# A change to a kernel

A Trainium2 kernel in Tile. Each change is traced through the code before it is run; then its result is given, and at the end why.

## The inputs

From the reference program:

~~~python
D_MODEL = 2048
BATCH = 1
SEQ = 256
DEPTH = 1
MEM_LEN = 256
MIX_W = D_MODEL
LRU_W = MIX_W // 4
LRU_BLOCKS = 4
LRU_CONV = 4
LRU_C = 8.0
ML_W = 3 * MIX_W // 8
ML_HEADS = 4
ML_DH = ML_W // ML_HEADS
ML_QKV_BLOCK = 4
ML_CONV = 4
ML_CHUNK = 128
MO_W = MIX_W - LRU_W - ML_W
MO_HEADS = 6
MO_DH = MO_W // MO_HEADS
MOBA_BLOCK = 256
MOBA_TOPK = 3
MOBA_Q_CHUNK = 16
XA_HEADS = 4
XA_DH = 128
XA_W = XA_HEADS * XA_DH
RMS_EPS = 1e-6
LN_EPS = 1e-5
NEG_INF = -1e30
SPLIT_SIZES = (LRU_W, LRU_W, ML_W, ML_W, ML_W, ML_HEADS, ML_HEADS, MO_W, MO_W, MO_W, MO_W)
IN_COLS = sum(SPLIT_SIZES)
SPLIT_POINTS = tuple(int(v) for v in np.cumsum(SPLIT_SIZES)[:-1])
kernel_name = "hybrid_lru_mlstm_moba_block"
~~~

The reference program's inputs, by name, type and shape:

~~~text
x: float32 [1, 256, 2048]
mem: float32 [1, 256, 2048]
mix_norm_g: float32 [1, 2048]
w_in: float32 [1, 2048, 6408]
lru_conv_w: float32 [1, 4, 512]
lru_conv_b: float32 [1, 512]
lru_wa: float32 [1, 4, 128, 128]
lru_ba: float32 [1, 512]
lru_wx: float32 [1, 4, 128, 128]
lru_bx: float32 [1, 512]
lru_lambda: float32 [1, 512]
ml_conv_w: float32 [1, 4, 768]
ml_conv_b: float32 [1, 768]
ml_wq: float32 [1, 192, 4, 4]
ml_wk: float32 [1, 192, 4, 4]
ml_wv: float32 [1, 192, 4, 4]
ml_bi: float32 [1, 4]
ml_bf: float32 [1, 4]
ml_norm_g: float32 [1, 768]
w_out: float32 [1, 2048, 2048]
xa_norm_g: float32 [1, 2048]
mem_norm_g: float32 [1, 2048]
xa_wq: float32 [1, 2048, 512]
xa_wkv: float32 [1, 2048, 1024]
xa_wo: float32 [1, 512, 2048]
final_norm_g: float32 [2048]
~~~

## The kernel

This version passes the check below.

~~~python
from collections import deque
from contextlib import ExitStack
import concourse.bass as bass
import concourse.tile as tile
from concourse import mybir
from concourse._compat import with_exitstack
from concourse.masks import make_identity
F32 = mybir.dt.float32
F32R = mybir.dt.float32r
AF = mybir.ActivationFunctionType
OP = mybir.AluOpType
AX = mybir.AxisListType
PSUM = bass.MemoryType.PSUM
T = 256
D = 2048
NK = D // 128
ML_DH = 192
RMS_EPS = 1e-6
LN_EPS = 1e-5
SLOPES = [0.25, 0.0625, 0.015625, 0.00390625, 0.5, 0.125]
DH_SCALE = 128 ** -0.5
ML_SCALE = ML_DH ** -0.5
O_LX, O_LZ, O_U, O_O, O_Z, O_IF, O_Q, O_K, O_V, O_MZ = (
    0, 512, 1024, 1792, 2560, 3328, 3336, 4104, 4872, 5640)
def _cols(*starts):
    return [(s, 128) for s in starts]
def _t(off, *tiles):
    return [off + 128 * i for i in tiles]
GROUPS = [
    ("lx", "w_in", "W", "x", _cols(*_t(O_LX, 0, 1, 2, 3))),
    ("u0", "w_in", "W", "x", _cols(*_t(O_U, 0, 1, 2, 3))),
    ("u1", "w_in", "W", "x", _cols(*_t(O_U, 4, 5), *_t(O_LZ, 0, 1))),
    ("o0", "w_in", "X", "x", [(O_O, 384), (O_IF, 8)]),
    ("o1", "w_in", "X", "x", [(O_O + 384, 384)]),
    ("q0", "w_in", "W", "x", _cols(*_t(O_LZ, 2, 3), *_t(O_Q, 0, 1))),
    ("q1", "w_in", "W", "x", _cols(*_t(O_Q, 2, 3, 4, 5))),
    ("k0", "w_in", "W", "x", _cols(*_t(O_K, 0, 1, 2, 3))),
    ("k1", "w_in", "W", "x", _cols(*_t(O_K, 4, 5), *_t(O_Z, 0, 1))),
    ("v0", "w_in", "X", "x", [(O_V, 384)]),
    ("v1", "w_in", "X", "x", [(O_V + 384, 384)]),
    ("z0", "w_in", "W", "x", _cols(*_t(O_Z, 2, 3, 4, 5))),
    ("z1", "w_in", "W", "x", _cols(*_t(O_MZ, 0, 1, 2, 3))),
    ("z2", "w_in", "W", "x", _cols(*_t(O_MZ, 4, 5))),
    ("out0", "w_out", "X", "y", [(0, 512)]),
    ("out1", "w_out", "X", "y", [(512, 512)]),
    ("out2", "w_out", "X", "y", [(1024, 512)]),
    ("out3", "w_out", "X", "y", [(1536, 512)]),
    ("ck", "xa_wkv", "W", "m", _cols(0, 128, 256, 384)),
    ("cq", "xa_wq", "X", "h", [(0, 512)]),
    ("cv", "xa_wkv", "X", "m", [(512, 512)]),
    ("wo0", "xa_wo", "X", "c", [(0, 512)]),
    ("wo1", "xa_wo", "X", "c", [(512, 512)]),
    ("wo2", "xa_wo", "X", "c", [(1024, 512)]),
    ("wo3", "xa_wo", "X", "c", [(1536, 512)]),
]
VEC = [("mix_g", 16), ("xa_g", 16), ("mem_g", 16), ("cw", 16), ("cb", 4), ("ba", 4), ("bx", 4),
       ("lam", 4), ("mcw", 24), ("mcb", 6), ("ng", 6), ("wq", 24), ("wk", 24), ("wv", 24), ("bif", 8)]
VO = {}
_n = 0
for _name, _w in VEC:
    VO[_name] = _n
    _n += _w
NV = _n
def _chunks():
    out, off = [], 0
    for g, (name, mat, kind, act, cols) in enumerate(GROUPS):
        n = sum(c for _, c in cols)
        nk = 4 if mat == "xa_wo" else NK
        for j in range(nk // 2):
            out.append((g, j, n, off))
            off += 2 * 128 * n
    return out, off
CHUNKS, WS_SIZE = _chunks()
@with_exitstack
def kernel_body(ctx: ExitStack, tc: tile.TileContext, xT, memT, x, mem, ws, vec_d, lw_d, fg_d, out):
    nc = tc.nc
    V, S, P, G = nc.vector, nc.scalar, nc.tensor, nc.gpsimd
    cst = ctx.enter_context(tc.tile_pool(name="cst", bufs=1))
    acts = ctx.enter_context(tc.tile_pool(name="acts", bufs=8))
    wraw = ctx.enter_context(tc.tile_pool(name="wraw", bufs=4))
    whl = ctx.enter_context(tc.tile_pool(name="whl", bufs=6))
    stage = ctx.enter_context(tc.tile_pool(name="stage", bufs=2))
    wk = ctx.enter_context(tc.tile_pool(name="wk", bufs=1))
    bdp = ctx.enter_context(tc.tile_pool(name="bdp", bufs=2))
    sm = ctx.enter_context(tc.tile_pool(name="sm", bufs=1))
    accp = ctx.enter_context(tc.tile_pool(name="accp", bufs=2, space=PSUM))
    psp = ctx.enter_context(tc.tile_pool(name="psp", bufs=4, space=PSUM))
    ctx.enter_context(tc.manual_schedule())
    RAW_BUFS, SPLIT_AHEAD = 4, 4
    nps = [0]
    def ps():
        nps[0] += 1
        return psp.tile([128, 512], F32, tag="ps", name=f"ps{nps[0]}")
    def big(tag, *shape):
        n = 1
        for s in shape:
            n *= s
        t = wk.tile([128, 1556], F32, tag=f"w{tag}", name=f"w{tag}")
        v = t[:, :n]
        if len(shape) == 2:
            v = v.rearrange("p (a b) -> p a b", a=shape[0])
        elif len(shape) == 3:
            v = v.rearrange("p (a b c) -> p a b c", a=shape[0], b=shape[1])
        return v
    def small(name, *shape):
        t = sm.tile([128, *shape], F32, name=name, tag=name)
        return t
    def tt(out, a, b, op):
        V.tensor_tensor(out, a, b, op)
    def stt(out, a, s, b, op0, op1):
        V.scalar_tensor_tensor(out, a, s, b, op0=op0, op1=op1)
    raw, hi_w, lo_w = {}, {}, {}
    vec = cst.tile([128, NV], F32, name="vec")
    def vc(name, i, n=1):
        return vec[:, VO[name] + i:VO[name] + i + n]
    def load(i):
        if i >= len(CHUNKS):
            return
        g, j, n, off = CHUNKS[i]
        r = wraw.tile([128, 1024], F32, tag="raw", name=f"raw{i}")
        raw[i] = r
        if i < 2:
            for kk in range(2):
                nc.sync.dma_start(r[:, kk * n:kk * n + n], bass.AP(tensor=ws.tensor, offset=ws.offset + off + kk * n,
                                                                  ap=[[2 * n, 128], [1, n]]))
            return
        nc.sync.dma_start(r[:, :2 * n], bass.AP(tensor=ws.tensor, offset=ws.offset + off,
                                                ap=[[2 * n, 128], [1, 2 * n]]))
    def split(i):
        if i >= len(CHUNKS):
            return
        g, j, n, off = CHUNKS[i]
        r = raw.pop(i)
        h = whl.tile([128, 1024], F32R, tag="wh", name=f"wh{i}")
        l = whl.tile([128, 1024], F32R, tag="wl", name=f"wl{i}")
        if i < 2:
            for kk in range(2):
                sl = slice(kk * n, (kk + 1) * n)
                S.activation(h[:, sl], r[:, sl], AF.Copy)
                tt(l[:, sl], r[:, sl], h[:, sl].bitcast(F32), OP.subtract)
        elif GROUPS[g][0] == "cq":
            for kk in range(2):
                sl = slice(kk * n, (kk + 1) * n)
                gk = vc("xa_g", 2 * j + kk)
                S.activation(h[:, sl], r[:, sl], AF.Copy, scale=gk)
                stt(l[:, sl], r[:, sl], gk, h[:, sl].bitcast(F32), OP.mult, OP.subtract)
        else:
            S.activation(h[:, :2 * n], r[:, :2 * n], AF.Copy)
            tt(l[:, :2 * n], r[:, :2 * n], h[:, :2 * n].bitcast(F32), OP.subtract)
        hi_w[i], lo_w[i] = h, l
    act_hi = {"x": [None] * 8, "y": [None] * 8, "m": [None] * 8, "h": [None] * 8, "c": [None] * 2}
    act_lo = {"x": [None] * 8, "y": [None] * 8, "m": [None] * 8, "h": [None] * 8, "c": [None] * 2}
    def act_pair(which, j):
        tag = "y" if which in "ym" else "x"
        h = acts.tile([128, 512], F32R, tag="h" + tag, name=f"ah_{which}{j}")
        l = acts.tile([128, 512], F32R, tag="l" + tag, name=f"al_{which}{j}")
        act_hi[which][j], act_lo[which][j] = h, l
        return h, l
    staged = {}
    def stage_load(which, src, j):
        if which == "x":
            if j % 3 == 0:
                staged["big"] = big(5 + j // 3, 3, 2, 256)
            t = staged["big"][:, j % 3]
        else:
            t = stage.tile([128, 2, 256], F32, tag="st", name=f"st_{which}{j}")
        staged[which, j] = t
        nc.sync.dma_start(t, src[:, 2 * j:2 * j + 2, :])
    def stage_split(which, gname, j):
        t = staged.pop((which, j))
        h, l = act_pair(which, j)
        for kk in range(2):
            sl = slice(kk * 256, kk * 256 + 256)
            gk = vc(gname, 2 * j + kk)
            S.activation(h[:, sl], t[:, kk, :], AF.Copy, scale=gk)
            stt(l[:, sl], t[:, kk, :], gk, h[:, sl].bitcast(F32), OP.mult, OP.subtract)
        return t
    def split_pair(which, j, src):
        h, l = act_pair(which, j)
        S.activation(h, src, AF.Copy)
        tt(l, src, h.bitcast(F32), OP.subtract)
    acc = {}
    def mm(i):
        g, j, n, off = CHUNKS[i]
        name, mat, kind, act, cols = GROUPS[g]
        h, l = hi_w.pop(i), lo_w.pop(i)
        if j == 0:
            acc[g] = accp.tile([128, 2, 512], F32, tag="acc", name=f"acc_{name}")
        a = acc[g]
        xh, xl = act_hi[act][j], act_lo[act][j]
        for kk in range(2):
            first = j == 0 and kk == 0
            last = j == 7 and kk == 1
            if kind == "W":
                mv_h, mv_l = xh[:, kk * 256:kk * 256 + 256], xl[:, kk * 256:kk * 256 + 256]
                for m in range(n // 128):
                    o = a[:, m // 2, (m % 2) * 256:(m % 2) * 256 + 256]
                    sl = slice(kk * n + m * 128, kk * n + m * 128 + 128)
                    P.matmul(o, h[:, sl], mv_h, start=first and m % 2 == 0, stop=False, skip_group_check=True)
                    P.matmul(o, h[:, sl], mv_l, start=False, stop=False, skip_group_check=True)
                    P.matmul(o, l[:, sl], mv_h, start=False, stop=last, skip_group_check=True)
            else:
                mh, ml = h[:, kk * n:kk * n + n], l[:, kk * n:kk * n + n]
                for t in range(2):
                    o = a[:, t, :n]
                    sl = slice(kk * 256 + t * 128, kk * 256 + t * 128 + 128)
                    P.matmul(o, xh[:, sl], mh, start=first, stop=False)
                    P.matmul(o, xh[:, sl], ml, start=False, stop=False)
                    P.matmul(o, xl[:, sl], mh, start=False, stop=last)
    nc.scalar.dma_start(vec, vec_d)
    for j in range(3):
        stage_load("x", xT, j)
        load(j)
    ident = cst.tile([128, 128], F32, name="ident")
    make_identity(nc, ident)
    ones = cst.tile([128, 256], F32, name="ones")
    V.memset(ones, 1.0)
    lw = big(9, 8, 128)
    def iota_dist(tile_ap, base):
        n = tile_ap.shape[-1]
        G.iota(tile_ap, pattern=[[-1, n]], base=base, channel_multiplier=1, allow_small_or_imprecise_dtypes=True)
        G.affine_select(tile_ap, tile_ap, pattern=[[-1, n]], compare_op=OP.is_ge, fill=1e32, base=base,
                        channel_multiplier=1)
    dmask = cst.tile([128, 32, 4], F32, name="dmask")
    bd = {}
    def expand(name):
        t = bdp.tile([128, 6, 128], F32, name=f"bd_{name}", tag="bd")
        bd[name] = t
        for c in range(6):
            G.tensor_tensor(t[:, c, :].rearrange("p (b o) -> p b o", o=4), dmask,
                            vc(name, 4 * c, 4)[:, None, :].to_broadcast([128, 32, 4]), OP.mult)
    def late_consts():
        G.memset(dmask, 1.0)
        G.affine_select(dmask, dmask, pattern=[[-4, 32], [0, 4]], compare_op=OP.is_ge, fill=0.0, base=0,
                        channel_multiplier=1)
        G.affine_select(dmask, dmask, pattern=[[4, 32], [0, 4]], compare_op=OP.is_ge, fill=0.0, base=3,
                        channel_multiplier=-1)
        expand("wq")
        expand("wk")
    half = small("half", 8)
    V.memset(half, -0.5)
    def rstd_of(out_t, ssq, n, eps):
        V.tensor_scalar(out_t, ssq, 1.0 / n, eps, op0=OP.mult, op1=OP.add)
        w = out_t.shape[-1]
        G.tensor_tensor(out_t, out_t, half[:, :w], OP.pow)
    def log1p(out_t, e, name):
        n = e.shape[-1]
        s, q, s2 = small(name + "_s", n), small(name + "_q", n), small(name + "_s2", n)
        V.tensor_scalar(q, e, 2.0, None, op0=OP.add)
        V.reciprocal(q, q)
        tt(s, e, q, OP.mult)
        tt(s2, s, s, OP.mult)
        V.tensor_scalar(q, s2, 1.0 / 15.0, None, op0=OP.mult)
        for c in (13, 11, 9, 7, 5, 3):
            stt(q, q, 1.0 / c, s2, OP.add, OP.mult)
        stt(q, q, 1.0, s, OP.add, OP.mult)
        V.tensor_scalar(out_t, q, 2.0, None, op0=OP.mult)
    sp8, nsp8 = small("sp8", 4), small("nsp8", 4)
    def softplus_lam():
        lam = vc("lam", 0, 4)
        e, m = small("sp_e", 4), small("sp_m", 4)
        stt(e, lam, -1.0, lam, OP.mult, OP.max)
        S.activation(e, e, AF.Exp, scale=-1.0)
        log1p(sp8, e, "sp")
        V.tensor_scalar(m, lam, -1.0, 0.0, op0=OP.mult, op1=OP.max)
        tt(sp8, sp8, m, OP.add)
        V.tensor_scalar(sp8, sp8, 8.0, None, op0=OP.mult)
        V.tensor_scalar(nsp8, sp8, -1.0, None, op0=OP.mult)
    rstd = {}
    rrow = {}
    sq = {}
    def square(which, t, j):
        if j == 0:
            sq[which] = small("mask", 512)
            S.activation(sq[which], t.rearrange("p a b -> p (a b)"), AF.Square)
        else:
            q = small("yt", 512)
            S.activation(q, t.rearrange("p a b -> p (a b)"), AF.Square)
            G.tensor_tensor(sq[which], sq[which], q, OP.add)
    def stats(which):
        p = ps()
        for t in range(2):
            for kk in range(2):
                P.matmul(p[:, t:t + 1], sq[which][:, kk * 256 + t * 128:kk * 256 + t * 128 + 128], ones[:, 0:1],
                         start=kk == 0, stop=kk == 1)
        r = small(f"rstd_{which}", 2)
        rstd[which] = r
        rstd_of(r, p[:, 0:2], D, RMS_EPS)
        d = small("yt", 512)[:, :256].rearrange("p (a b) -> p a b", a=2)
        for t in range(2):
            V.tensor_scalar(d[:, t, :], ident, r[:, t:t + 1], None, op0=OP.mult)
        yield
        p = ps()
        P.matmul(p[:, :256], ones[:, :128], d.rearrange("p a b -> p (a b)"), start=True, stop=True)
        rr = small("rrow", 256)
        rrow[which] = rr
        S.activation(rr, p[:, :256], AF.Copy)
    def rb(which):
        return rrow[which][:, None, :].to_broadcast([128, 2, 256])
    def bank(a, b):
        return a[:, b, :].rearrange("p (a b) -> p a b", a=2)
    L = {}
    def lru_evac(a):
        xp = big(1, 4, 259)
        L["xp"] = xp
        V.memset(xp[:, :, 0:3], 0.0)
        for b in range(2):
            tt(xp[:, 2 * b:2 * b + 2, 3:259], bank(a, b), rb("x"), OP.mult)
        yield
    def lru_core():
        xp = L["xp"]
        xc = big(2, 4, 256)
        for c in range(4):
            S.activation(xc[:, c, :], xp[:, c, 0:256], AF.Identity, scale=vc("cw", 4 * c), bias=vc("cb", c))
            for j in range(1, 4):
                stt(xc[:, c, :], xp[:, c, j:j + 256], vc("cw", 4 * c + j), xc[:, c, :], OP.mult, OP.add)
            yield
        r, ig = big(3, 4, 256), big(4, 4, 256)
        for c in range(4):
            p = ps()
            P.matmul(p[:, :256], lw[:, c, :], xc[:, c, :], start=True, stop=True)
            P.matmul(p[:, 256:], lw[:, 4 + c, :], xc[:, c, :], start=True, stop=True)
            S.activation(r[:, c, :], p[:, :256], AF.Sigmoid, bias=vc("ba", c))
            S.activation(ig[:, c, :], p[:, 256:], AF.Sigmoid, bias=vc("bx", c))
            yield
        aa, th = big(5, 4, 256), big(6, 4, 256)
        for c in range(4):
            S.activation(aa[:, c, :], r[:, c, :], AF.Exp, scale=nsp8[:, c:c + 1])
            S.activation(th[:, c, :], r[:, c, :], AF.Tanh, scale=sp8[:, c:c + 1])
            if c % 2:
                yield
        tt(r, aa, aa, OP.mult)
        yield
        stt(th, r, 1.0, th, OP.add, OP.mult)
        yield
        S.activation(th, th, AF.Sqrt)
        tt(ig, ig, xc, OP.mult)
        yield
        tt(ig, th, ig, OP.mult)
        yield
        for c in range(4):
            V.tensor_tensor_scan(r[:, c, :], aa[:, c, :], ig[:, c, :], 0.0, op0=OP.mult, op1=OP.add)
        L["h"] = r
        yield
    def silu_evac(dst, a, b):
        tt(dst, bank(a, b), rb("x"), OP.mult)
        S.activation(dst, dst, AF.Silu)
    def lru_z(a, b, c):
        if c == 0:
            L["sz"] = big(1, 4, 256)
        silu_evac(L["sz"][:, c:c + 2, :], a, b)
        yield
    def lru_y():
        for j in range(2):
            yt = small("yt", 512)
            tt(yt, L["h"][:, 2 * j:2 * j + 2, :].rearrange("p a b -> p (a b)"),
               L["sz"][:, 2 * j:2 * j + 2, :].rearrange("p a b -> p (a b)"), OP.mult)
            split_pair("y", j, yt)
            yield
    M = {}
    def u_evac(a, b, c):
        if c == 0:
            M["u"] = big(7, 6, 259)
            V.memset(M["u"][:, :, 0:3], 0.0)
        tt(M["u"][:, c:c + 2, 3:259], bank(a, b), rb("x"), OP.mult)
        yield
    def ml_conv():
        u, uc = M["u"], big(8, 6, 256)
        M["uc"] = uc
        for c in range(6):
            S.activation(uc[:, c, :], u[:, c, 0:256], AF.Identity, scale=vc("mcw", 4 * c), bias=vc("mcb", c))
            for j in range(1, 4):
                stt(uc[:, c, :], u[:, c, j:j + 256], vc("mcw", 4 * c + j), uc[:, c, :], OP.mult, OP.add)
            yield
        for c in range(0, 6, 2):
            S.activation(uc[:, c:c + 2, :], uc[:, c:c + 2, :], AF.Silu)
        yield
        yield
    def o_evac(a, part):
        if part == 0:
            M["o"] = big(9, 2, 768)
            M["if"] = small("if", 2, 8)
            for t in range(2):
                stt(M["if"][:, t, :], a[:, t, 384:392], rstd["x"][:, t:t + 1], vc("bif", 0, 8), OP.mult, OP.add)
        for t in range(2):
            S.activation(M["o"][:, t, part * 384:part * 384 + 384], a[:, t, :384], AF.Sigmoid,
                         scale=rstd["x"][:, t:t + 1])
        yield
    def ml_gates():
        iff = M["if"]
        lf, e = small("lf", 8), small("lf_e", 8)
        f = iff[:, :, 4:8]
        e3 = e.rearrange("p (a b) -> p a b", a=2)
        lf3 = lf.rearrange("p (a b) -> p a b", a=2)
        stt(e3, f, -1.0, f, OP.mult, OP.max)
        S.activation(e, e, AF.Exp, scale=-1.0)
        log1p(lf, e, "lf")
        stt(lf3, f, 0.0, lf3, OP.min, OP.subtract)
        cmask = small("mask", 512)[:, :384]
        M["mask"] = cmask
        G.memset(cmask, 0.0)
        for sl, n in ((slice(0, 256), 256), (slice(256, 384), 128)):
            G.affine_select(cmask[:, sl], cmask[:, sl], pattern=[[1, n]], compare_op=OP.is_ge, fill=-1e30, base=0,
                            channel_multiplier=-1)
        w = big(6, 6, 256)[:4]
        sel = w[:, 4:6, :].rearrange("p a (b c) -> p (a b) c", b=2)
        M["sel"] = sel
        G.memset(sel, 1.0)
        for h in range(4):
            G.affine_select(sel[:, h, :], sel[:, h, :], pattern=[[0, 128]], compare_op=OP.is_equal, fill=0.0,
                            base=-h, channel_multiplier=1)
        yield
        p = ps()
        for t in range(2):
            P.transpose(p[:4, t * 128:t * 128 + 128], lf3[:, t, :], ident)
            P.transpose(p[:4, 256 + t * 128:256 + t * 128 + 128], iff[:, t, 0:4], ident)
        cb, av, cm, ncm = (w[:, i, :] for i in range(4))
        V.tensor_tensor_scan(cb, ones[:4, :], p[:4, 0:256], 0.0, op0=OP.mult, op1=OP.add)
        tt(av, p[:4, 256:512], cb, OP.subtract)
        V.tensor_tensor_scan(cm, ones[:4, :], av, 0.0, op0=OP.mult, op1=OP.max)
        V.tensor_scalar(ncm, cm, -1.0, None, op0=OP.mult)
        tt(cb, ncm, cb, OP.subtract)
        M["ncm"] = ncm
        yield
        p = ps()
        for t in range(2):
            P.transpose(p[:, t * 8:t * 8 + 4], av[:, t * 128:t * 128 + 128], ident[:4, :4])
            P.transpose(p[:, t * 8 + 4:t * 8 + 8], cb[:, t * 128:t * 128 + 128], ident[:4, :4])
        p3 = p[:, :16].rearrange("p (a b) -> p a b", a=2)
        acol, enb = small("acol", 2, 4), small("enb", 2, 4)
        V.tensor_copy(acol, p3[:, :, 0:4])
        S.activation(enb, p3[:, :, 4:8], AF.Exp)
        M["acol"], M["enb"] = acol, enb
        yield
    def ml_qkv():
        u, uc = M["u"], M["uc"]
        qT, kT, v = big(2, 6, 256), big(5, 6, 256), big(4, 2, 4, 193)
        M["q"], M["k"], M["v"] = qT, kT, v
        V.memset(v[:, :, :, 192:193], 1.0)
        for dst, w, sc in ((qT, "wq", 1.0), (kT, "wk", ML_SCALE)):
            for c in range(0, 6, 2):
                p = ps()
                for cc in range(2):
                    P.matmul(p[:, cc * 256:cc * 256 + 256], bd[w][:, c + cc, :], uc[:, c + cc, :], start=True, stop=True)
                S.activation(dst[:, c:c + 2, :], p.rearrange("p (a b) -> p a b", a=2), AF.Copy, scale=sc)
                yield
            if w == "wq":
                expand("wv")
        for t in range(2):
            for hp in range(2):
                p = ps()
                for c in range(3):
                    P.matmul(p[:, c * 128:c * 128 + 128], u[:, 3 * hp + c, 3 + t * 128:3 + t * 128 + 128],
                             bd["wv"][:, 3 * hp + c, :], start=True, stop=True)
                S.activation(v[:, t, 2 * hp:2 * hp + 2, 0:192], p[:, :384].rearrange("p (a b) -> p a b", a=2), AF.Copy)
            yield
    FULL = [0, 2, 3, 5]
    HALF = [(1, 0), (1, 64), (4, 0), (4, 64)]
    def ml_heads():
        qT, kT, v = M["q"], M["k"], M["v"]
        acol, ncm, cmask = M["acol"], M["ncm"], M["mask"]
        hh = big(3, 2, 768)
        M["h"] = hh
        E, Sp, PT, ND = {}, {}, {}, {}
        def scores(h):
            pn = ps()
            P.matmul(pn[:, :256], M["sel"][:, h, :], ncm, start=True, stop=True)
            e = small(f"mo_l{h % 2}", 384)
            E[h] = e
            stt(e[:, :256], pn[:, :256], acol[:, 0, h:h + 1], cmask[:, :256], OP.add, OP.add)
            stt(e[:, 256:], pn[:, 128:256], acol[:, 1, h:h + 1], cmask[:, 256:], OP.add, OP.add)
            S.activation(e, e, AF.Exp)
            p = ps()
            f, (hf, b) = FULL[h], HALF[h]
            for sl, s0, j0 in ((slice(0, 256), 0, 0), (slice(256, 384), 128, 128)):
                P.matmul(p[:, sl], kT[:, f, s0:s0 + 128], qT[:, f, j0:256], start=True, stop=False)
                P.matmul(p[:, sl], kT[b:b + 64, hf, s0:s0 + 128], qT[b:b + 64, hf, j0:256], start=False, stop=True)
            tt(e, p[:, :384], e, OP.mult)
        def values(h):
            e = E[h]
            for t in range(2):
                if h % 2 == 0:
                    ND[t] = ps()
                o = ND[t][:, (h % 2) * 193:(h % 2) * 193 + 193]
                P.matmul(o, e[:, t * 128:t * 128 + 128], v[:, 0, h, :], start=True, stop=t == 0)
                if t:
                    P.matmul(o, e[:, 256:384], v[:, 1, h, :], start=False, stop=True)
        def outputs(hp):
            for t in range(2):
                nd = ND[t][:, :386].rearrange("p (a b) -> p a b", a=2)
                rd = small("ml_rd", 2)
                tt(rd, nd[:, :, 192], M["enb"][:, t, 2 * hp:2 * hp + 2], OP.max)
                stt(rd, nd[:, :, 192], -1.0, rd, OP.mult, OP.max)
                V.reciprocal(rd, rd)
                for hh_ in range(2):
                    h = 2 * hp + hh_
                    sl = slice(h * 192, h * 192 + 192)
                    stt(hh[:, t, sl], nd[:, hh_, 0:192], rd[:, hh_:hh_ + 1], M["o"][:, t, sl], OP.mult, OP.mult)
        for n in range(6):
            if n < 4:
                scores(n)
            yield
            if 1 <= n <= 4:
                values(n - 1)
            yield
            if n in (2, 4):
                outputs(n // 2 - 1)
            yield
    def ml_norm():
        hh = M["h"]
        mv, rs = small("ml_mv", 8, 2), small("ml_rs", 8)
        for t in range(2):
            for h in range(4):
                st = small("ml_st", 6)
                V.bn_stats(st, hh[:, t, h * 192:h * 192 + 192])
                V.bn_aggr(mv[:, 4 * t + h, :], st)
            yield
        V.tensor_scalar(rs, mv[:, :, 1], LN_EPS, None, op0=OP.add)
        G.tensor_tensor(rs, rs, half[:, :8], OP.pow)
        yield
        for t in range(2):
            for h in range(4):
                sl = slice(h * 192, h * 192 + 192)
                i = 4 * t + h
                V.tensor_scalar(hh[:, t, sl], hh[:, t, sl], mv[:, i, 0:1], rs[:, i:i + 1], op0=OP.subtract, op1=OP.mult)
            yield
        hT = big(5, 6, 256)
        M["hT"] = hT
        for c in range(0, 6, 2):
            p = ps()
            for cc in range(2):
                for t in range(2):
                    P.transpose(p[:, cc * 256 + t * 128:cc * 256 + t * 128 + 128],
                                hh[:, t, (c + cc) * 128:(c + cc) * 128 + 128], ident)
            for cc in range(2):
                S.activation(hT[:, c + cc, :], p[:, cc * 256:cc * 256 + 256], AF.Copy, scale=vc("ng", c + cc))
            yield
    def ml_z(a, b, c):
        if c == 0:
            M["sz"] = big(6, 6, 256)
        silu_evac(M["sz"][:, c:c + 2, :], a, b)
        yield
    def gated_y(src, sz, base):
        for j in range(3):
            yt = small("yt", 512)
            tt(yt, src[:, 2 * j:2 * j + 2, :].rearrange("p a b -> p (a b)"),
               sz[:, 2 * j:2 * j + 2, :].rearrange("p a b -> p (a b)"), OP.mult)
            split_pair("y", base + j, yt)
            yield
    B = {}
    def qk_evac(which, tag, a, b, c):
        if c == 0:
            B[which] = big(tag, 6, 256)
        tt(B[which][:, c:c + 2, :], bank(a, b), rb("x"), OP.mult)
        yield
    def v_evac(a, part):
        if part == 0:
            B["v"] = big(9, 2, 768)
        for t in range(2):
            S.activation(B["v"][:, t, part * 384:part * 384 + 384], a[:, t, :384], AF.Copy, scale=rstd["x"][:, t:t + 1])
        yield
    def mo_heads():
        q, k, v = B["q"], B["k"], B["v"]
        dist = small("mask", 512)[:, :384]
        iota_dist(dist[:, :128], 0)
        iota_dist(dist[:, 128:], 128)
        oT = big(1, 6, 256)
        B["o"] = oT
        Lg, PT = {}, {}
        def scores(h):
            p = ps()
            P.matmul(p[:, 0:128], q[:, h, 0:128], k[:, h, 0:128], start=True, stop=True)
            P.matmul(p[:, 128:384], q[:, h, 128:256], k[:, h, :], start=True, stop=True)
            l = small(f"mo_l{h % 2}", 384)
            Lg[h] = l
            stt(l, dist, -SLOPES[h] / DH_SCALE, p[:, :384], OP.mult, OP.add)
            mx, sm_ = small(f"mo_mx{h % 3}", 2), small(f"mo_sm{h % 3}", 2)
            V.reduce_max(mx[:, 0:1], l[:, 0:128], axis=AX.X)
            V.reduce_max(mx[:, 1:2], l[:, 128:384], axis=AX.X)
            V.tensor_scalar(mx, mx, -DH_SCALE, None, op0=OP.mult)
            for t, sl in ((0, slice(0, 128)), (1, slice(128, 384))):
                S.activation(l[:, sl], l[:, sl], AF.Exp, scale=DH_SCALE, bias=mx[:, t:t + 1], accum_out=sm_[:, t:t + 1])
            V.reciprocal(sm_, sm_)
            for t, sl in ((0, slice(0, 128)), (1, slice(128, 384))):
                V.tensor_scalar(l[:, sl], l[:, sl], sm_[:, t:t + 1], None, op0=OP.mult)
        def transposes(h):
            l = Lg[h]
            p = ps()
            for i in range(3):
                P.transpose(p[:, i * 128:i * 128 + 128], l[:, i * 128:i * 128 + 128], ident)
            pt = small(f"mo_p{h % 2}", 384)
            PT[h] = pt
            S.activation(pt, p[:, :384], AF.Copy)
        def values(h):
            pt = PT[h]
            p = ps()
            vs = slice(h * 128, h * 128 + 128)
            P.matmul(p[:, 0:256], v[:, 0, vs], pt[:, 0:256], start=True, stop=False, skip_group_check=True)
            P.matmul(p[:, 128:256], v[:, 1, vs], pt[:, 256:384], start=False, stop=True, skip_group_check=True)
            V.tensor_copy(oT[:, h, :], p[:, 0:256])
        for n in range(8):
            if n >= 2:
                values(n - 2)
            if 1 <= n <= 6:
                transposes(n - 1)
            if n < 6:
                scores(n)
            yield
    def mo_z(a, b, c):
        if c == 0:
            B["sz"] = big(2, 6, 256)
        silu_evac(B["sz"][:, c:c + 2, :], a, b)
        yield
    def mo_y(j0, j1):
        for j in range(j0, j1):
            yt = small("yt", 512)
            tt(yt, B["o"][:, 2 * j:2 * j + 2, :].rearrange("p a b -> p (a b)"),
               B["sz"][:, 2 * j:2 * j + 2, :].rearrange("p a b -> p (a b)"), OP.mult)
            split_pair("y", 5 + j, yt)
            yield
    X1 = {}
    XT_TAGS = (3, 4, 7, 8)
    ssq1 = small("ssq1", 2, 4)
    def x1_load(g):
        X1[g] = big(XT_TAGS[g], 2, 512)
        nc.sync.dma_start(X1[g], bass.AP(tensor=x.tensor, offset=x.offset + g * 512,
                                         ap=[[D, 128], [128 * D, 2], [1, 512]]))
        return
        yield
    def x1_evac(a, g):
        t1 = X1[g]
        for t in range(2):
            tt(t1[:, t, :], a[:, t, :], t1[:, t, :], OP.add)
            junk = small("yt", 512)
            S.activation(junk, t1[:, t, :], AF.Square, accum_out=ssq1[:, t, g:g + 1])
        yield
        for j in range(2):
            p = ps()
            for kk in range(2):
                for t in range(2):
                    P.transpose(p[:, kk * 256 + t * 128:kk * 256 + t * 128 + 128],
                                t1[:, t, (2 * j + kk) * 128:(2 * j + kk) * 128 + 128], ident)
            split_pair("h", 2 * g + j, p)
            yield
    def x1_rstd():
        r = small("rstd_1", 2)
        rstd["1"] = r
        V.reduce_sum(r, ssq1, axis=AX.X)
        rstd_of(r, r, D, RMS_EPS)
        yield
    C = {}
    def ck_evac(a):
        C["k"] = big(1, 4, 256)
        for b in range(2):
            tt(C["k"][:, 2 * b:2 * b + 2, :], bank(a, b), rb("m"), OP.mult)
        yield
    def cq_evac(a):
        q = big(2, 2, 512)
        for t in range(2):
            S.activation(q[:, t, :], a[:, t, :], AF.Copy, scale=rstd["1"][:, t:t + 1])
        yield
        qT = big(5, 2, 512)
        for t in range(2):
            p = ps()
            for h in range(4):
                P.transpose(p[:, h * 128:h * 128 + 128], q[:, t, h * 128:h * 128 + 128], ident)
            S.activation(qT[:, t, :], p, AF.Copy)
        yield
        pr = [big(6, 4, 256), big(9, 4, 256)]
        for t in range(2):
            mx, sm_ = small(f"ca_mx{t}", 4), small(f"ca_sm{t}", 4)
            for hp in range(2):
                p = ps()
                for hh_ in range(2):
                    h = 2 * hp + hh_
                    P.matmul(p[:, hh_ * 256:hh_ * 256 + 256], qT[:, t, h * 128:h * 128 + 128], C["k"][:, h, :],
                             start=True, stop=True)
                V.reduce_max(mx[:, 2 * hp:2 * hp + 2], p.rearrange("p (a b) -> p a b", a=2), axis=AX.X)
                V.tensor_scalar(mx[:, 2 * hp:2 * hp + 2], mx[:, 2 * hp:2 * hp + 2], -DH_SCALE, None, op0=OP.mult)
                for hh_ in range(2):
                    h = 2 * hp + hh_
                    S.activation(pr[t][:, h, :], p[:, hh_ * 256:hh_ * 256 + 256], AF.Exp, scale=DH_SCALE,
                                 bias=mx[:, h:h + 1], accum_out=sm_[:, h:h + 1])
            V.reciprocal(sm_, sm_)
            for h in range(4):
                V.tensor_scalar(pr[t][:, h, :], pr[t][:, h, :], sm_[:, h:h + 1], None, op0=OP.mult)
            yield
        C["pT"] = [big(2, 4, 2, 128), big(5, 4, 2, 128)]
        for t in range(2):
            for hp in range(2):
                p = ps()
                for i in range(4):
                    h, m = 2 * hp + i // 2, i % 2
                    P.transpose(p[:, i * 128:i * 128 + 128], pr[t][:, h, m * 128:m * 128 + 128], ident)
                S.activation(C["pT"][t][:, 2 * hp:2 * hp + 2, :, :].rearrange("p a b c -> p (a b c)"), p, AF.Copy)
            yield
    def cv_out(a):
        v = big(6, 2, 512)
        for t in range(2):
            S.activation(v[:, t, :], a[:, t, :], AF.Copy, scale=rstd["m"][:, t:t + 1])
        C["oh"], C["ol"] = [], []
        for t in range(2):
            p = ps()
            for h in range(4):
                for m in range(2):
                    P.matmul(p[:, h * 128:h * 128 + 128], v[:, m, h * 128:h * 128 + 128], C["pT"][t][:, h, m, :],
                             start=m == 0, stop=m == 1)
            oh, ol = act_pair("c", t)
            S.activation(oh, p, AF.Copy)
            tt(ol, p, oh.bitcast(F32), OP.subtract)
            C["oh"].append(oh)
            C["ol"].append(ol)
    ssq2 = small("ssq2", 2, 4)
    fgt = []
    def fg_load(tags):
        for i, tag in enumerate(tags):
            t = big(tag, 1024)
            fgt.append(t)
            nc.sync.dma_start(t, bass.AP(tensor=fg_d.tensor, offset=fg_d.offset + i * 1024, ap=[[0, 128], [1, 1024]]))
    def wo_unit(first, g, t):
        p = ps()
        for h in range(4):
            i = first + 2 * g + h // 2
            hw, lw_ = hi_w[i], lo_w[i]
            sl, n = slice(h * 128, h * 128 + 128), (h % 2) * 512
            P.matmul(p, C["oh"][t][:, sl], hw[:, n:n + 512], start=h == 0, stop=False)
            P.matmul(p, C["oh"][t][:, sl], lw_[:, n:n + 512], start=False, stop=False)
            P.matmul(p, C["ol"][t][:, sl], hw[:, n:n + 512], start=False, stop=h == 3)
        x1 = X1[g][:, t, :]
        tt(x1, p, x1, OP.add)
        S.activation(p, x1, AF.Square, accum_out=ssq2[:, t, g:g + 1])
        tt(x1, x1, fgt[g // 2][:, (g % 2) * 512:(g % 2) * 512 + 512], OP.mult)
    def final(t):
        r = small(f"rstd_2{t}", 1)
        V.reduce_sum(r, ssq2[:, t, :], axis=AX.X)
        rstd_of(r, r, D, RMS_EPS)
        for g in range(4):
            x1 = X1[g][:, t, :]
            if g % 2:
                S.activation(x1, x1, AF.Copy, scale=r)
                nc.scalar.dma_start(out[t * 128:t * 128 + 128, g * 512:g * 512 + 512], x1)
            else:
                V.tensor_scalar(x1, x1, r, None, op0=OP.mult)
                nc.sync.dma_start(out[t * 128:t * 128 + 128, g * 512:g * 512 + 512], x1)
    queue = deque()
    def bg(*gens):
        queue.extend(gens)
    def urgent(*gens):
        for g in reversed(gens):
            queue.appendleft(g)
    def step():
        while queue:
            try:
                next(queue[0])
                return
            except StopIteration:
                queue.popleft()
    def drain():
        while queue:
            step()
    def call(f, *args):
        f(*args)
        yield
    def done(name, a):
        if name == "lx":
            urgent(lru_evac(a))
            bg(call(softplus_lam), lru_core())
        elif name == "u0":
            urgent(u_evac(a, 0, 0), u_evac(a, 1, 2))
        elif name == "u1":
            urgent(u_evac(a, 0, 4), lru_z(a, 1, 0))
            bg(ml_conv(), ml_qkv())
        elif name == "o0":
            urgent(o_evac(a, 0))
            bg(ml_gates())
        elif name == "o1":
            urgent(o_evac(a, 1))
        elif name == "q0":
            urgent(lru_z(a, 0, 2), qk_evac("q", 7, a, 1, 0))
            bg(lru_y(), ml_heads())
        elif name == "q1":
            urgent(qk_evac("q", 7, a, 0, 2), qk_evac("q", 7, a, 1, 4))
        elif name == "k0":
            urgent(qk_evac("k", 8, a, 0, 0), qk_evac("k", 8, a, 1, 2))
            bg(ml_norm())
        elif name == "k1":
            urgent(qk_evac("k", 8, a, 0, 4), ml_z(a, 1, 0))
        elif name == "v0":
            urgent(v_evac(a, 0))
        elif name == "v1":
            urgent(v_evac(a, 1))
            bg(mo_heads())
        elif name == "z0":
            urgent(ml_z(a, 0, 2), ml_z(a, 1, 4))
            bg(gated_y(M["hT"], M["sz"], 2))
        elif name == "z1":
            urgent(mo_z(a, 0, 0), mo_z(a, 1, 2))
            bg(mo_y(0, 2))
        elif name == "z2":
            urgent(mo_z(a, 0, 4))
            bg(mo_y(2, 3), x1_load(0), x1_load(1), x1_load(2), x1_load(3))
        elif name.startswith("out"):
            g = int(name[3])
            urgent(x1_evac(a, g))
            if g == 3:
                bg(x1_rstd(), stats("m"))
        elif name == "ck":
            urgent(ck_evac(a))
        elif name == "cq":
            urgent(cq_evac(a))
        elif name == "cv":
            C["acc"] = a
    first_wo = next(i for i, c in enumerate(CHUNKS) if GROUPS[c[0]][0] == "wo0")
    NS = first_wo
    xt = {}
    for j in range(2):
        xt[j] = stage_split("x", "mix_g", j)
        split(j)
    for j in range(3, 8):
        stage_load("x", xT, j)
        if j < 6:
            load(j)
    nl, nsx, nsp, nsq = 6, 2, 2, 0
    for i in range(NS):
        while nsx < 8 and nsx <= i + 2:
            xt[nsx] = stage_split("x", "mix_g", nsx)
            nsx += 1
        while nsp <= min(i + SPLIT_AHEAD, max(i + 2, 2 * i - 2)):
            split(nsp)
            nsp += 1
            while nl < nsp + RAW_BUFS:
                load(nl)
                nl += 1
        mm(i)
        if i == 0:
            late_consts()
        if i == 3:
            nc.sync.dma_start(lw, lw_d)
        while nsq < nsx and nsq < 2 * i - 2:
            square("x", xt[nsq], nsq)
            nsq += 1
            if nsq == 8:
                bg(stats("x"))
        g, j = CHUNKS[i][:2]
        if GROUPS[g][0] == "out3":
            if j == 0:
                stage_load("m", memT, 0)
                stage_load("m", memT, 1)
            square("m", stage_split("m", "mem_g", j), j)
            if j < 6:
                stage_load("m", memT, j + 2)
        if j == 7:
            done(GROUPS[g][0], acc.pop(g))
        step()
    drain()
    cv_out(C["acc"])
    fg_load((1, 9))
    while nsp < first_wo + 6:
        split(nsp)
        nsp += 1
        load(nl)
        nl += 1
    wo_unit(first_wo, 0, 0)
    wo_unit(first_wo, 0, 1)
    while nsp < len(CHUNKS):
        split(nsp)
        nsp += 1
    for g in range(1, 4):
        wo_unit(first_wo, g, 0)
    final(0)
    for g in range(1, 4):
        wo_unit(first_wo, g, 1)
    final(1)
def kernel(**inputs):
    import numpy as np
    import concourse.bacc as bacc
    from concourse.bass_utils import run_bass_kernel_spmd
    a = {k: np.asarray(v) for k, v in inputs.items()}
    x, mem = a["x"][0], a["mem"][0]
    def tok_t(m):
        return np.ascontiguousarray(m.T.reshape(NK, 128, T).transpose(1, 0, 2))
    mats = {k: a[k][0] for k in ("w_in", "w_out", "xa_wq", "xa_wkv", "xa_wo")}
    parts = []
    for name, mat, kind, act, cols in GROUPS:
        w = np.concatenate([mats[mat][:, s:s + c] for s, c in cols], axis=1)
        n = w.shape[1]
        w = w.reshape(-1, 2, 128, n).transpose(0, 2, 1, 3)
        parts.append(w.reshape(-1))
    ws = np.concatenate(parts)
    def col(v):
        return v.reshape(-1, 128).T
    def taps(w):
        return w.T.reshape(-1, 128, 4).transpose(1, 0, 2).reshape(128, -1)
    def blocks(w):
        return w.reshape(6, 128, 4).transpose(1, 0, 2).reshape(128, 24)
    vec = np.concatenate([
        col(a["mix_norm_g"][0]), col(a["xa_norm_g"][0]), col(a["mem_norm_g"][0]),
        taps(a["lru_conv_w"][0]), col(a["lru_conv_b"][0]), col(a["lru_ba"][0]), col(a["lru_bx"][0]),
        col(a["lru_lambda"][0]), taps(a["ml_conv_w"][0]), col(a["ml_conv_b"][0]), col(a["ml_norm_g"][0]),
        blocks(a["ml_wq"][0]), blocks(a["ml_wk"][0]), blocks(a["ml_wv"][0]),
        np.tile(np.concatenate([a["ml_bi"][0], a["ml_bf"][0]])[None, :], (128, 1))], axis=1)
    lw = np.concatenate([a["lru_wa"][0], a["lru_wx"][0]], axis=0).transpose(1, 0, 2)
    arrays = {"xT": tok_t(x), "memT": tok_t(mem), "x": x, "mem": mem, "ws": ws, "vec": vec, "lw": lw,
              "fg": a["final_norm_g"]}
    arrays = {k: np.ascontiguousarray(v) for k, v in arrays.items()}
    nc = bacc.Bacc("TRN2", target_bir_lowering=False, num_devices=1)
    aps = [nc.dram_tensor(k, v.shape, F32, kind="ExternalInput").ap() for k, v in arrays.items()]
    out = nc.dram_tensor("out", (T, D), F32, kind="ExternalOutput").ap()
    with tile.TileContext(nc) as tc:
        kernel_body(tc, *aps, out)
    r = run_bass_kernel_spmd(nc, [arrays], core_ids=[0])
    return r.results[0]["out"].reshape(1, T, D)
~~~

## The check

Each version is built for the chip and then run in the instruction-level simulator with its race detector on. The run must end, and the outputs must be finite and agree with the reference within bounds. A version can fail by a data race, a semaphore race, a deadlock, NaN or inf, wrong values, a read of memory that it has not written, or a refusal by the build. The simulator fills memory that was never written with NaN and refuses most reads of bytes that still belong to an earlier tile. Tile gives a tile its slot at its first write; tiles of one tag take their slots in the order in which the code first writes them, while other ready work may be reordered; a deadlock over slots is found when the kernel is built. The race detector takes semaphore waits and drains, with what follows from them, as order. Queue order serves between TensorE's matmuls and transposes, except in the row-tile case below; on another engine it does not order a compute instruction's write after an earlier compute instruction's read, whatever the distance. It also counts as data races, when nothing orders them, two engines on one PSUM bank and 32-partition quadrant, reads included; two matmuls from different row tiles of one tiling mode into one bank and quadrant; and two Pool instructions in which different Q7 cores both read or both write the same 16 partitions, the cores being counted from each operand's start partition. A wait on an engine's compute instruction covers its earlier compute instructions. Most reads of SBUF or PSUM bytes last written under another tensor's name are refused, padding included.

## Change 1, to the kernel above

~~~diff
--- before.py
+++ after.py
@@ -77,16 +77,15 @@
     V, S, P, G = nc.vector, nc.scalar, nc.tensor, nc.gpsimd
     cst = ctx.enter_context(tc.tile_pool(name="cst", bufs=1))
     acts = ctx.enter_context(tc.tile_pool(name="acts", bufs=8))
-    wraw = ctx.enter_context(tc.tile_pool(name="wraw", bufs=4))
+    wraw = ctx.enter_context(tc.tile_pool(name="wraw", bufs=5))
     whl = ctx.enter_context(tc.tile_pool(name="whl", bufs=6))
-    stage = ctx.enter_context(tc.tile_pool(name="stage", bufs=2))
     wk = ctx.enter_context(tc.tile_pool(name="wk", bufs=1))
     bdp = ctx.enter_context(tc.tile_pool(name="bdp", bufs=2))
     sm = ctx.enter_context(tc.tile_pool(name="sm", bufs=1))
     accp = ctx.enter_context(tc.tile_pool(name="accp", bufs=2, space=PSUM))
     psp = ctx.enter_context(tc.tile_pool(name="psp", bufs=4, space=PSUM))
     ctx.enter_context(tc.manual_schedule())
-    RAW_BUFS, SPLIT_AHEAD = 4, 4
+    RAW_BUFS, SPLIT_AHEAD = 5, 4
     nps = [0]
     def ps():
         nps[0] += 1
@@ -158,23 +157,19 @@
         return h, l
     staged = {}
     def stage_load(which, src, j):
-        if which == "x":
-            if j % 3 == 0:
-                staged["big"] = big(5 + j // 3, 3, 2, 256)
-            t = staged["big"][:, j % 3]
-        else:
-            t = stage.tile([128, 2, 256], F32, tag="st", name=f"st_{which}{j}")
+        if j % 3 == 0:
+            staged["big"] = big({"x": (5, 6, 7), "m": (5, 6, 9)}[which][j // 3], 3, 2, 256)
+        t = staged["big"][:, j % 3]
         staged[which, j] = t
         nc.sync.dma_start(t, src[:, 2 * j:2 * j + 2, :])
     def stage_split(which, gname, j):
-        t = staged.pop((which, j))
+        t = staged[which, j]
         h, l = act_pair(which, j)
         for kk in range(2):
             sl = slice(kk * 256, kk * 256 + 256)
             gk = vc(gname, 2 * j + kk)
             S.activation(h[:, sl], t[:, kk, :], AF.Copy, scale=gk)
             stt(l[:, sl], t[:, kk, :], gk, h[:, sl].bitcast(F32), OP.mult, OP.subtract)
-        return t
     def split_pair(which, j, src):
         h, l = act_pair(which, j)
         S.activation(h, src, AF.Copy)
@@ -269,7 +264,8 @@
     rstd = {}
     rrow = {}
     sq = {}
-    def square(which, t, j):
+    def square(which, j):
+        t = staged[which, j]
         if j == 0:
             sq[which] = small("mask", 512)
             S.activation(sq[which], t.rearrange("p a b -> p (a b)"), AF.Square)
@@ -465,7 +461,7 @@
         def scores(h):
             pn = ps()
             P.matmul(pn[:, :256], M["sel"][:, h, :], ncm, start=True, stop=True)
-            e = small(f"mo_l{h % 2}", 384)
+            e = small(f"mo_l{h % 3}", 384)
             E[h] = e
             stt(e[:, :256], pn[:, :256], acol[:, 0, h:h + 1], cmask[:, :256], OP.add, OP.add)
             stt(e[:, 256:], pn[:, 128:256], acol[:, 1, h:h + 1], cmask[:, 256:], OP.add, OP.add)
@@ -571,7 +567,7 @@
             p = ps()
             P.matmul(p[:, 0:128], q[:, h, 0:128], k[:, h, 0:128], start=True, stop=True)
             P.matmul(p[:, 128:384], q[:, h, 128:256], k[:, h, :], start=True, stop=True)
-            l = small(f"mo_l{h % 2}", 384)
+            l = small(f"mo_l{h % 3}", 384)
             Lg[h] = l
             stt(l, dist, -SLOPES[h] / DH_SCALE, p[:, :384], OP.mult, OP.add)
             mx, sm_ = small(f"mo_mx{h % 3}", 2), small(f"mo_sm{h % 3}", 2)
@@ -598,11 +594,11 @@
             P.matmul(p[:, 0:256], v[:, 0, vs], pt[:, 0:256], start=True, stop=False, skip_group_check=True)
             P.matmul(p[:, 128:256], v[:, 1, vs], pt[:, 256:384], start=False, stop=True, skip_group_check=True)
             V.tensor_copy(oT[:, h, :], p[:, 0:256])
-        for n in range(8):
-            if n >= 2:
-                values(n - 2)
-            if 1 <= n <= 6:
-                transposes(n - 1)
+        for n in range(9):
+            if n >= 3:
+                values(n - 3)
+            if 2 <= n <= 7:
+                transposes(n - 2)
             if n < 6:
                 scores(n)
             yield
@@ -712,6 +708,7 @@
             C["ol"].append(ol)
     ssq2 = small("ssq2", 2, 4)
     fgt = []
+    XG = {}
     def fg_load(tags):
         for i, tag in enumerate(tags):
             t = big(tag, 1024)
@@ -729,13 +726,15 @@
         x1 = X1[g][:, t, :]
         tt(x1, p, x1, OP.add)
         S.activation(p, x1, AF.Square, accum_out=ssq2[:, t, g:g + 1])
-        tt(x1, x1, fgt[g // 2][:, (g % 2) * 512:(g % 2) * 512 + 512], OP.mult)
+        xg = acts.tile([128, 512], F32, tag="hy", name=f"xg{g}{t}")
+        XG[g, t] = xg
+        tt(xg, x1, fgt[g // 2][:, (g % 2) * 512:(g % 2) * 512 + 512], OP.mult)
     def final(t):
         r = small(f"rstd_2{t}", 1)
         V.reduce_sum(r, ssq2[:, t, :], axis=AX.X)
         rstd_of(r, r, D, RMS_EPS)
         for g in range(4):
-            x1 = X1[g][:, t, :]
+            x1 = XG[g, t]
             if g % 2:
                 S.activation(x1, x1, AF.Copy, scale=r)
                 nc.scalar.dma_start(out[t * 128:t * 128 + 128, g * 512:g * 512 + 512], x1)
@@ -758,13 +757,24 @@
     def drain():
         while queue:
             step()
+    def idle(n):
+        for _ in range(n):
+            yield
+    def mem_stats():
+        for j in range(8):
+            stage_load("m", memT, j)
+        yield
+        for j in range(8):
+            square("m", j)
+            yield
+        yield from idle(2)
+        yield from stats("m")
     def call(f, *args):
         f(*args)
         yield
     def done(name, a):
         if name == "lx":
-            urgent(lru_evac(a))
-            bg(call(softplus_lam), lru_core())
+            bg(idle(5), stats("x"), idle(1), lru_evac(a), call(softplus_lam), lru_core())
         elif name == "u0":
             urgent(u_evac(a, 0, 0), u_evac(a, 1, 2))
         elif name == "u1":
@@ -798,12 +808,12 @@
             bg(mo_y(0, 2))
         elif name == "z2":
             urgent(mo_z(a, 0, 4))
-            bg(mo_y(2, 3), x1_load(0), x1_load(1), x1_load(2), x1_load(3))
+            bg(mo_y(2, 3), x1_load(0), x1_load(1), x1_load(2), x1_load(3), mem_stats())
         elif name.startswith("out"):
             g = int(name[3])
             urgent(x1_evac(a, g))
             if g == 3:
-                bg(x1_rstd(), stats("m"))
+                bg(x1_rstd())
         elif name == "ck":
             urgent(ck_evac(a))
         elif name == "cq":
@@ -812,9 +822,8 @@
             C["acc"] = a
     first_wo = next(i for i, c in enumerate(CHUNKS) if GROUPS[c[0]][0] == "wo0")
     NS = first_wo
-    xt = {}
     for j in range(2):
-        xt[j] = stage_split("x", "mix_g", j)
+        stage_split("x", "mix_g", j)
         split(j)
     for j in range(3, 8):
         stage_load("x", xT, j)
@@ -823,7 +832,7 @@
     nl, nsx, nsp, nsq = 6, 2, 2, 0
     for i in range(NS):
         while nsx < 8 and nsx <= i + 2:
-            xt[nsx] = stage_split("x", "mix_g", nsx)
+            stage_split("x", "mix_g", nsx)
             nsx += 1
         while nsp <= min(i + SPLIT_AHEAD, max(i + 2, 2 * i - 2)):
             split(nsp)
@@ -836,19 +845,12 @@
             late_consts()
         if i == 3:
             nc.sync.dma_start(lw, lw_d)
-        while nsq < nsx and nsq < 2 * i - 2:
-            square("x", xt[nsq], nsq)
+        while nsq < 8 and nsq < i - 1:
+            square("x", nsq)
             nsq += 1
-            if nsq == 8:
-                bg(stats("x"))
         g, j = CHUNKS[i][:2]
         if GROUPS[g][0] == "out3":
-            if j == 0:
-                stage_load("m", memT, 0)
-                stage_load("m", memT, 1)
-            square("m", stage_split("m", "mem_g", j), j)
-            if j < 6:
-                stage_load("m", memT, j + 2)
+            stage_split("m", "mem_g", j)
         if j == 7:
             done(GROUPS[g][0], acc.pop(g))
         step()
~~~

### Trace

1. Hunks, in order.
- The `wraw` pool goes from 4 to 5 buffers, the `stage` pool is removed, and `RAW_BUFS` becomes 5.
- `stage_load` puts memory tiles in `big` tags 5, 6, 9. `stage_split` keeps the `staged` entry and `square` looks it up.
- The two `scores` functions use tags `mo_l{h % 3}`, and the MoBA loop runs 9 trips.
- `wo_unit` writes `xg` in tag `hy`, and `final` reads `XG`.
- New generators are `idle` and `mem_stats`. At "lx" done, the queue gets `idle(5), stats("x"), idle(1), lru_evac(a)`, all in the background.
- `mem_stats()` is queued at z2 and `stats("m")` leaves out3. The x squares are paced one per trip.

2. SBUF space. The Trainium skill's SBUF page gives 224 KiB active minus 16 KiB of scratch per partition, so 208 KiB = 212992 bytes. The sum after the change, with 32-byte padding:
- `cst`: vec has 196 columns, 784 padded to 800; ident 512; ones 1024; dmask 512. Total 2848.
- `acts`: tags hx, lx, hy, ly, 8 x 2048 each = 65536.
- `wraw`: 5 x 4096 = 20480.
- `whl`: 2 tags x 6 x 4096 = 49152.
- `wk`: 9 tags x 1556 x 4 = 6224, padded to 6240, = 56160.
- `bdp`: 2 x 3072 = 6144.
Subtotal 200320.

3. The `sm` pool. The large tiles are mask 2048, yt 2048, rrow 1024, mo_l0 to mo_l2 at 1536 each = 4608, and mo_p0 and mo_p1 3072. These make 12800. The small ones take 32 bytes each, except `if` and `ml_mv` at 64:
- half, sp8, nsp8, sp_e, sp_m, three sp_ temporaries: 8 units.
- lf, lf_e, three lf_ temporaries, acol, enb: 7.
- if and ml_mv: 4.
- rstd_x, rstd_m, rstd_1, rstd_20, rstd_21: 5.
- mo_mx and mo_sm: 6.
- ml_rd, ml_rs, ml_st, ssq1, ssq2: 5.
- ca_mx and ca_sm: 4.
That is 39 units = 1248. The `sm` total is 14048.

4. Grand total: 200320 + 14048 = 214368, which is 1376 over 212992. The same sum for the passing version takes off 4096 (wraw), adds 4096 (stage, 2 x 2048) and takes off 1536 (mo_l2). It gives 212832, which fits with 160 to spare. The stage-for-raw exchange is neutral, so the new tag `mo_l2` is what overflows. All pools are entered on one `ExitStack`, so none shares space with another. Padding does not decide it: the large tiles of `sm` with unpadded pools already reach 212960, and a few small tiles pass the limit.

5. Is the delayed queue safe for the `wk` tags, each with one slot? Number the steps so that step s runs at i = s + 6. Before, `stats("x")` was queued at i=5 and consumed by i=6, so `lru_evac` took step 1. Now steps 1-5 are idle, 6 is stats, 7 is idle with stats' second half, and 8 is `lru_evac`. u0 takes 9 and 10, softplus 11. `lru_core` has 15 yields, interrupted at 17, 18 (u1) and 25 (o0), and ends at 29. `ml_conv` has 8 yields with o1 at 33 and ends at 38. `ml_qkv` takes 39 and 40.

6. q0 is done at i=47, step 41. Its urgent entries are `lru_z` at 41 and `qk_evac("q", 7, a, 1, 0)` at 42. The latter runs `B[which] = big(tag, 6, 256)` and writes tag 7. `ml_qkv` resumes at 43 to 48, and its last two trips read `u[:, 3 * hp + c, ...]`, where `M["u"] = big(7, 6, 259)`. These reads are traced at 47 and 48, after the new tile's first write. The w7 slot is to be given at step 42 while its old tile still has readers at 47 and 48. In the order written under `manual_schedule`, that write waits for a release that follows it. Before the change `ml_qkv` ended ahead of step 41. This is a cycle over slots.

7. Tag 6 shows the same shape. `ml_heads` starts at 56, k0 takes 57 and 58, and trip 7 falls at 64. k1 takes 65 and 66, where `ml_z` writes `big(6, 6, 256)`. `scores(3)` is the tenth trip, at 69, and reads `M["sel"]` and `ncm` in the old tag 6 tile. Here PE reaches that read without waiting for the `ml_z` write, since the chunks up to 76 are already split, so this is a stall and no second cycle. Tags 1 and 9 hold: the xp reads end at 15, before `lru_z` at 18, and the `lw` reads end at 21, before `o_evac` at 25.

8. Does `rrow["x"]` exist for its readers? It is written at step 7, and `lru_evac` reads it at step 8. The x squares end at i=9, while stats' first half runs at i=12. This closes.

9. Do the memory tiles exist before out3 starts at i=136? Background and urgent steps before `mem_stats` total 107, so its loads fall near i=114. Tags 5, 6, 9 had their last readers in `gated_y` and `mo_heads`, queued earlier. `cq_evac` takes the tags again after the last `stage_split("m", ...)`. `ah_m` tiles reuse the y slots after `mm(i)` of the same trip. This closes.

10. MoBA rotation: at trip n, `transposes(n - 2)` precedes `scores(n)`, and `mo_l` has three tags. `values(n - 3)` reads `mo_p{(n-3) % 2}` before `transposes(n - 2)` writes the other one. The last trip, n=8, does `values(5)`. `xg` takes 8 `hy` slots after the "m" readers of cv. All operands are legal SBUF fp32 tiles for VectorE. These close.

11. Ranking. The overflow of 1376 bytes is certain and needs no schedule, since pool sizes are known once the tiles are declared. The slot cycle on tag 7 is also certain by the trace, but it is found only when slots are given out in scheduling. The forecast is that the build first refuses for lack of SBUF space. The deadlock would be next, and is the outcome if the space check comes later or the limit is looser than counted.

Verdict before the run: the build refuses it (chance of passing: 2 in 100).

### Result

The version was refused by the build.

~~~text
ValueError: Not enough space for pool "sm" with 13.71875 kb per partition, max_allocated=0 in MemoryType.SB. There was 12.21875 kb per partition left
  Pool allocated at kernel.py:84
  line 912, in kernel: kernel_body(tc, *aps, out)
~~~

## Why change 1 failed

Another version passed the same check. Against the failing version:

~~~diff
--- before.py
+++ after.py
@@ -77,7 +77,7 @@
     V, S, P, G = nc.vector, nc.scalar, nc.tensor, nc.gpsimd
     cst = ctx.enter_context(tc.tile_pool(name="cst", bufs=1))
     acts = ctx.enter_context(tc.tile_pool(name="acts", bufs=8))
-    wraw = ctx.enter_context(tc.tile_pool(name="wraw", bufs=5))
+    wraw = ctx.enter_context(tc.tile_pool(name="wraw", bufs=4))
     whl = ctx.enter_context(tc.tile_pool(name="whl", bufs=6))
     wk = ctx.enter_context(tc.tile_pool(name="wk", bufs=1))
     bdp = ctx.enter_context(tc.tile_pool(name="bdp", bufs=2))
@@ -85,7 +85,7 @@
     accp = ctx.enter_context(tc.tile_pool(name="accp", bufs=2, space=PSUM))
     psp = ctx.enter_context(tc.tile_pool(name="psp", bufs=4, space=PSUM))
     ctx.enter_context(tc.manual_schedule())
-    RAW_BUFS, SPLIT_AHEAD = 5, 4
+    RAW_BUFS, SPLIT_AHEAD = 4, 4
     nps = [0]
     def ps():
         nps[0] += 1
@@ -854,6 +854,8 @@
         if j == 7:
             done(GROUPS[g][0], acc.pop(g))
         step()
+        if 14 <= i < 40:
+            step()
     drain()
     cv_out(C["acc"])
     fg_load((1, 9))
~~~

The change adds a new tag to an SBUF that, by the message, was already full. `e = small(f"mo_l{h % 3}", 384)`, and the same tag in `mo_heads`, create tag `mo_l2`. In a pool with `bufs=1` that is 384 x 4 = 1536 bytes more per partition.

The other swap is neutral: a fifth `wraw` buffer costs 4096 bytes, and the removed `stage` pool (2 x 2048) gives back 4096.

The message gives the `sm` pool 13.71875 KiB = 14048 bytes, with 12.21875 KiB = 12512 left. The shortfall is 1536 bytes, exactly `mo_l2`. The rule is the builder's, read from the message: every open pool must fit in a partition at once. All pools sit on one `ExitStack`, so none shares space with another.

In the first passing kernel `sm` had only `mo_l0` and `mo_l1`, or 12512 bytes, which by this count filled the space with nothing over.

The repair sets `wraw` back to `bufs=4` and keeps `mo_l2`. That frees 4096 bytes, leaving 16608 for 14048, so 2560 are spare. `RAW_BUFS, SPLIT_AHEAD = 4, 4` keeps the load-ahead equal to the buffers. This cures the overflow and silences no check. The extra `step()` for `14 <= i < 40` only runs queued work earlier; it changes no pool size and has no part in the space.

On a chip. The build refuses this version, so no program exists and nothing reaches a chip.

The trace in hindsight. Steps 2 to 4 decided it, and the 14048 of step 3 matches the message exactly.

Step 4: "1376 over 212992" is false, as is its repeat in step 11, "The overflow of 1376 bytes"; the message gives 14048 - 12512 = 1536. "160 to spare" is false too: with the pool sums of step 2, the space ends at 212832 and the passing kernel has 0 spare. Where the 160 bytes go is not printed.

Step 7: "Tags 1 and 9 hold" fails for tag 9. `v_evac` writes it at step 73, while `outputs(1)` reads `M["o"]` at 75.

The slot cycle of step 6 recounts correctly but was not run, as the build stopped earlier. The passing version does not have it, since Tile would have found it while building.

To carry over. When a change adds a tag to a `bufs=1` pool in a nearly full SBUF, add up every pool in bytes and count each new tag of an f-string such as `h % 3`, because an even swap elsewhere leaves no room for it.
